# Rework of three waiting points: the bias-line store's queue, the order of the row gathers against the fold of squares, and the scheduling of the first norm on the vector engine

A Trainium2 kernel in raw Bass, reviewed for correctness before it was run.

## The reference

~~~python
import math
import jax, jax.numpy as jnp
from jax import lax
import numpy as np
D_MODEL = 2048
BATCH = 1
SEQ = 256
DEPTH = 1
HEAD_DIM = 128
A_Q_HEADS = 8
A_KV_HEADS = 2
A_GROUP = A_Q_HEADS // A_KV_HEADS
A_HALF_WINDOW = 128
B_PATTERNS = ((128, 1), (512, 4), (2048, 16))
B_GROUPS = 3
B_HEADS_PER_GROUP = 4
B_HEADS = B_GROUPS * B_HEADS_PER_GROUP
B_HALF_SPAN = 64
N_BUCKETS = 32
MAX_DISTANCE = 1024
N_ATTN_HEADS = A_Q_HEADS + B_HEADS
PEER_HEADS = 8
PEER_NKEYS = 128
PEER_EXPERTS = PEER_NKEYS * PEER_NKEYS
PEER_QDIM = 256
PEER_TOPK = 16
PEER_TOKEN_BLOCK = 128
EPS = 1e-6
A_Q_W = A_Q_HEADS * HEAD_DIM
A_KV_W = A_KV_HEADS * HEAD_DIM
B_W = B_HEADS * HEAD_DIM
B_OUT_W = B_HEADS_PER_GROUP * HEAD_DIM
IN_WIDTH = A_Q_W + 2 * A_KV_W + 3 * B_W + 2 * D_MODEL
kernel_name = "hybrid_gated_swa_dilated_peer"
def rms_norm(x, g):
    xf = x.astype(jnp.float32)
    y = xf * lax.rsqrt(jnp.mean(xf * xf, axis=-1, keepdims=True) + EPS)
    return (y * g.astype(jnp.float32)).astype(x.dtype)
def t5_bucket(rel):
    half = N_BUCKETS // 2
    max_exact = half // 2
    ret = jnp.where(rel > 0, half, 0)
    n = jnp.abs(rel)
    nf = jnp.maximum(n, 1).astype(jnp.float32)
    large = max_exact + (jnp.log(nf / max_exact) / math.log(MAX_DISTANCE / max_exact) * (half - max_exact)).astype(jnp.int32)
    large = jnp.minimum(large, half - 1)
    return ret + jnp.where(n < max_exact, n, large)
def banded_attention(q, k, v, half_w, dist_scale, bias_table, sink, with_lse):
    dt = q.dtype
    n, hk, g, l, hd = q.shape
    blk = half_w
    nb = -(-l // blk)
    pad = nb * blk - l
    q = jnp.pad(q, ((0, 0), (0, 0), (0, 0), (0, pad), (0, 0)))
    kp = jnp.pad(k, ((0, 0), (0, 0), (blk, blk + pad), (0, 0))).reshape(n, hk, nb + 2, blk, hd)
    vp = jnp.pad(v, ((0, 0), (0, 0), (blk, blk + pad), (0, 0))).reshape(n, hk, nb + 2, blk, hd)
    kb = jnp.concatenate([kp[:, :, :-2], kp[:, :, 1:-1], kp[:, :, 2:]], axis=3)
    vb = jnp.concatenate([vp[:, :, :-2], vp[:, :, 1:-1], vp[:, :, 2:]], axis=3)
    qb = q.reshape(n, hk, g, nb, blk, hd)
    s = jnp.einsum('nhgbqd,nhbkd->nhgbqk', qb, kb, preferred_element_type=jnp.float32) * (hd ** -0.5)
    delta = jnp.arange(3 * blk)[None, :] - blk - jnp.arange(blk)[:, None]
    bias = bias_table[t5_bucket(delta * dist_scale)].astype(jnp.float32)
    bias = jnp.transpose(bias, (2, 3, 0, 1))[:, :, None]
    kpos = jnp.arange(nb)[:, None] * blk - blk + jnp.arange(3 * blk)[None, :]
    valid = (jnp.abs(delta) <= half_w)[None] & ((kpos >= 0) & (kpos < l))[:, None, :]
    s = jnp.where(valid, s + bias, -jnp.inf)
    m = jnp.max(s, axis=-1)
    if sink is not None:
        sk = sink.astype(jnp.float32)[None, :, :, None, None]
        m = jnp.maximum(m, sk)
    p = jnp.exp(s - m[..., None])
    denom = jnp.sum(p, axis=-1)
    if sink is not None:
        denom = denom + jnp.exp(sk - m)
    o = jnp.einsum('nhgbqk,nhbkd->nhgbqd', p, vb.astype(jnp.float32)) / denom[..., None]
    o = o.reshape(n, hk, g, nb * blk, hd)[:, :, :, :l].astype(dt)
    if with_lse:
        lse = (m + jnp.log(denom)).reshape(n, hk, g, nb * blk)[..., :l]
        return o, lse
    return o, None
def to_strided(t, d):
    b, s, h, hd = t.shape
    return t.reshape(b, s // d, d, h, hd).transpose(0, 2, 3, 1, 4).reshape(b * d, h, s // d, hd)
def from_strided(t, b, d):
    _, h, l, hd = t.shape
    return t.reshape(b, d, h, l, hd).transpose(0, 3, 1, 2, 4).reshape(b, l * d, h, hd)
def mixer_windowed_gqa(q, k, v, bias_a, sink):
    b, s, _ = q.shape
    qh = q.reshape(b, s, A_KV_HEADS, A_GROUP, HEAD_DIM).transpose(0, 2, 3, 1, 4)
    kh = k.reshape(b, s, A_KV_HEADS, HEAD_DIM).transpose(0, 2, 1, 3)
    vh = v.reshape(b, s, A_KV_HEADS, HEAD_DIM).transpose(0, 2, 1, 3)
    o, _ = banded_attention(qh, kh, vh, A_HALF_WINDOW, 1,
                            bias_a.reshape(N_BUCKETS, A_KV_HEADS, A_GROUP),
                            sink.reshape(A_KV_HEADS, A_GROUP), False)
    return o.transpose(0, 3, 1, 2, 4).reshape(b, s, A_Q_W)
def mixer_dilated(q, k, v, bias_b):
    b, s, _ = q.shape
    gw = B_HEADS_PER_GROUP * HEAD_DIM
    outs, lses = [], []
    for gi in range(B_GROUPS):
        d = B_PATTERNS[gi][1]
        sl = slice(gi * gw, (gi + 1) * gw)
        qg = to_strided(q[..., sl].reshape(b, s, B_HEADS_PER_GROUP, HEAD_DIM), d)[:, :, None]
        kg = to_strided(k[..., sl].reshape(b, s, B_HEADS_PER_GROUP, HEAD_DIM), d)
        vg = to_strided(v[..., sl].reshape(b, s, B_HEADS_PER_GROUP, HEAD_DIM), d)
        tb = bias_b[:, gi * B_HEADS_PER_GROUP:(gi + 1) * B_HEADS_PER_GROUP][:, :, None]
        o, lse = banded_attention(qg, kg, vg, B_HALF_SPAN, d, tb, None, True)
        outs.append(from_strided(o[:, :, 0], b, d).astype(jnp.float32))
        lses.append(lse[:, :, 0].reshape(b, d, B_HEADS_PER_GROUP, s // d).transpose(0, 3, 1, 2).reshape(b, s, B_HEADS_PER_GROUP))
    w = jax.nn.softmax(jnp.stack(lses, axis=0), axis=0)
    o = jnp.sum(w[..., None] * jnp.stack(outs, axis=0), axis=0)
    return o.reshape(b, s, B_OUT_W).astype(q.dtype)
def peer_ffn(h, w_pq, sub_keys, expert_u, expert_v):
    b, s, d = h.shape
    t = h.reshape(b * s, d)
    n_tok = b * s
    q = (t @ w_pq).reshape(n_tok, PEER_HEADS, 2, PEER_QDIM // 2)
    sc = jnp.einsum('thcd,hckd->thck', q, sub_keys, preferred_element_type=jnp.float32)
    top_s, top_i = lax.top_k(sc, PEER_TOPK)
    cand_s = (top_s[:, :, 0, :, None] + top_s[:, :, 1, None, :]).reshape(n_tok, PEER_HEADS, PEER_TOPK * PEER_TOPK)
    cand_i = (top_i[:, :, 0, :, None] * PEER_NKEYS + top_i[:, :, 1, None, :]).reshape(n_tok, PEER_HEADS, PEER_TOPK * PEER_TOPK)
    best_s, best_j = lax.top_k(cand_s, PEER_TOPK)
    expert_idx = jnp.take_along_axis(cand_i, best_j, axis=-1)
    gate = jax.nn.softmax(best_s, axis=-1)
    nblk = n_tok // PEER_TOKEN_BLOCK
    def block_fn(args):
        tb, ib, gb = args
        u = expert_u[ib]
        a = jax.nn.gelu(jnp.einsum('thkd,td->thk', u, tb, preferred_element_type=jnp.float32), approximate=False)
        vv = expert_v[ib]
        return jnp.einsum('thk,thkd->td', (gb * a).astype(vv.dtype), vv)
    out = lax.map(block_fn, (t.reshape(nblk, PEER_TOKEN_BLOCK, d),
                             expert_idx.reshape(nblk, PEER_TOKEN_BLOCK, PEER_HEADS, PEER_TOPK),
                             gate.reshape(nblk, PEER_TOKEN_BLOCK, PEER_HEADS, PEER_TOPK)))
    return out.reshape(b, s, d).astype(h.dtype)
def setup_inputs(seed: int = 0) -> dict:
    key = jax.random.key(seed)
    ks = jax.random.split(key, 16)
    f32 = jnp.float32
    nrm = lambda k, shape, scale: jax.random.normal(k, shape, f32) * scale
    return {
        "x": nrm(ks[0], (BATCH, SEQ, D_MODEL), 1.0),
        "rel_bias": nrm(ks[1], (N_BUCKETS, N_ATTN_HEADS), 0.5),
        "norm_mix_g": 1.0 + nrm(ks[2], (DEPTH, D_MODEL), 0.01),
        "w_in": nrm(ks[3], (DEPTH, D_MODEL, IN_WIDTH), D_MODEL ** -0.5),
        "sink_a": nrm(ks[4], (DEPTH, A_Q_HEADS), 0.5),
        "w_oa": nrm(ks[5], (DEPTH, A_Q_W, D_MODEL), A_Q_W ** -0.5),
        "w_ob": nrm(ks[6], (DEPTH, B_OUT_W, D_MODEL), B_OUT_W ** -0.5),
        "w_out": nrm(ks[7], (DEPTH, D_MODEL, D_MODEL), D_MODEL ** -0.5),
        "norm_ffn_g": 1.0 + nrm(ks[8], (DEPTH, D_MODEL), 0.01),
        "peer_wq": nrm(ks[9], (DEPTH, D_MODEL, PEER_HEADS * PEER_QDIM), D_MODEL ** -0.5),
        "peer_keys": nrm(ks[10], (DEPTH, PEER_HEADS, 2, PEER_NKEYS, PEER_QDIM // 2), (PEER_QDIM // 2) ** -0.5),
        "peer_u": nrm(ks[11], (DEPTH, PEER_EXPERTS, D_MODEL), D_MODEL ** -0.5),
        "peer_v": nrm(ks[12], (DEPTH, PEER_EXPERTS, D_MODEL), PEER_HEADS ** -0.5),
        "norm_final_g": 1.0 + nrm(ks[13], (D_MODEL,), 0.01),
    }
def reference(x, rel_bias, norm_mix_g, w_in, sink_a, w_oa, w_ob, w_out, norm_ffn_g,
              peer_wq, peer_keys, peer_u, peer_v, norm_final_g):
    splits = [A_Q_W, A_KV_W, A_KV_W, B_W, B_W, B_W, D_MODEL, D_MODEL]
    bounds = [int(c) for c in np.cumsum(splits)[:-1]]
    bias_a = rel_bias[:, :A_Q_HEADS]
    bias_b = rel_bias[:, A_Q_HEADS:]
    for layer in range(DEPTH):
        h = rms_norm(x, norm_mix_g[layer])
        proj = jnp.einsum('bsd,de->bse', h, w_in[layer])
        qa, ka, va, qb, kb, vb, ga, gb = jnp.split(proj, bounds, axis=-1)
        ya = mixer_windowed_gqa(qa, ka, va, bias_a, sink_a[layer]) @ w_oa[layer]
        yb = mixer_dilated(qb, kb, vb, bias_b) @ w_ob[layer]
        merged = jax.nn.sigmoid(ga) * ya + jax.nn.sigmoid(gb) * yb
        x = x + merged @ w_out[layer]
        h = rms_norm(x, norm_ffn_g[layer])
        x = x + peer_ffn(h, peer_wq[layer], peer_keys[layer], peer_u[layer], peer_v[layer])
    return rms_norm(x, norm_final_g)
_drawn_inputs = setup_inputs
def setup_inputs(seed=0):
    import zlib
    import numpy as np
    out = dict(_drawn_inputs(seed))
    spreads = {}
    factors = {'norm_mix_g': 6.396, 'sink_a': 8.0, 'norm_ffn_g': 22.984, 'norm_final_g': 30.776}
    for name, (base, spread) in spreads.items():
        noise = np.random.default_rng([zlib.crc32(name.encode()), seed]).standard_normal(out[name].shape)
        drawn = base * np.exp(spread * noise) if base else spread * noise
        out[name] = __import__('jax').numpy.asarray(drawn.astype(out[name].dtype))
    for name, factor in factors.items():
        out[name] = (out[name] * factor).astype(out[name].dtype)
    return out
~~~

## The kernel before

This version passed the check below.

Parts that the change does not touch are left out, as marked.

~~~python
from contextlib import ExitStack
import numpy as np
import concourse.bass as bass
from concourse import mybir
F32 = mybir.dt.float32
F32R = mybir.dt.float32r
BF16 = mybir.dt.bfloat16
U32 = mybir.dt.uint32
ALU = mybir.AluOpType
ACT = mybir.ActivationFunctionType
AX = mybir.AxisListType
P = 128
T = 256
TT = T // P
D = 2048
KT = D // P
HD = 128
A_Q, A_KV = 8, 2
A_GROUP = A_Q // A_KV
B_G, B_S = 3, 4
B_H = B_G * B_S
HEADS = A_Q + B_H
B_PATTERNS = ((128, 1), (512, 4), (2048, 16))
N_BUCKETS, MAX_DISTANCE = 32, 1024
SCALE = HD ** -0.5
PH, NK, TOPK = 8, 128, 16
HC = 2 * PH
EPS = 1e-6
NEG = -1e30
LOWEST = -3.0e38
CW = 1024
RAW, LOS = 4, 2
BODY = 4
N_QK, N_V, N_GATE = A_Q + B_H + A_KV + B_H, A_KV + B_H, 2 * KT
CHUNKS = {"qk": 2 * N_QK, "v": 2 * N_V, "gate": 2 * N_GATE, "o": KT + KT // 2,
          "out": 2 * KT, "pq": 2 * HC, "u": 2 * NK, "down": 2 * NK}
BLOCKS = {"qk": N_QK, "v": N_V, "gate": N_GATE, "o": KT, "out": KT, "pq": HC, "u": NK}
# ... lines 38 to 44 left out
N_BIAS = 384
N_DELTA = 512
SLANT = 4
N_ROWS = N_BUCKETS + 1 + B_G
# ... lines 49 to 64 left out
def head_kinds():
    kinds = np.zeros((1 + B_G, HEADS), np.float32)
    kinds[0, :A_Q] = 1.0
    for g in range(B_G):
        kinds[1 + g, A_Q + g * B_S:A_Q + (g + 1) * B_S] = 1.0
    return kinds
UR = TT * PH + 6
U0 = UR + 2
J_KEPT = 2 * U0 - 1
S = 32
TD = T - S
COPIES = P // S
PICKS = PH * TOPK // COPIES
STEPS = 2 * PICKS
PAIRS = TD // 2
UG = U0 + PAIRS // BODY
SPREAD_BANKS = (2, 3, 4, 7)
SPREADS = len(SPREAD_BANKS)
# ... lines 83 to 87 left out
ROWS_AT = (20, 21, 22, 26)
ROW_BANKS = (2, 3, 4, 2)
HALF = CHUNKS["down"] // BODY // 2
ACTS = 4
INDEXED = UR - 2
PICK_AT = {1: {PH + 1: (0, 1, 2, 3), PH + 2: (4, 5, None, 6), PH + 3: (None, 7, None, 8), PH + 4: (None, None, None, 9),
# ... lines 94 to 97 left out
SOFT_AT = {1: ((PH + 1, 0), (PH + 1, 2), (PH + 3, 0), (PH + 3, 2), (PH + 4, 0)),
           0: ((2 * PH + 1, 0), (2 * PH + 1, 2), (2 * PH + 3, 0), (2 * PH + 4, 0), (2 * PH + 5, 0))}
EXP_AT = {1: PH + 2, 0: 2 * PH + 2}
PAIR_AT = ((2 * PH + 2, 2), (2 * PH + 2, 3))
WEIGHED = (STEPS - (UG - UR) - 2 * (CHUNKS["u"] // BODY - UG) + 1) // 2
def dots_of(it, s):
    if it < UG:
        return (it - UR,) if s == 3 and it >= UR else ()
    n = UG - UR + 2 * (it - UG) + s // 2
    return (n,) if s % 2 and n < STEPS else ()
def adds_of(c, half):
    first, apart = (2, 7 / 2) if half else ((WEIGHED + 2) * BODY, 11 / 4)
    return tuple(m for m in range(PICKS) if first + int(m * apart) == c)
O_ORDER = [("a", 0), ("b", 0), ("a", 1)]
for _n in range(1, KT // 2):
    O_ORDER += [("b", _n), ("a", 2 * _n), ("a", 2 * _n + 1)]
O_DONE = [()] * len(O_ORDER)
# ... lines 115 to 119 left out
BARE = 3
ATT_PARTS = ((0, 4), (4, 8), (8, A_Q + B_S - 1), (A_Q + B_S - 1, A_Q + B_S))
# ... lines 122 to 140 left out
def run(eng, body, name, *fs, steps=None, per=0, carried=(), carry=False, peel=1):
    count = CHUNKS[name] // BODY
    def late(it, s):
        for f, lag in fs:
            if s >= lag or not (isinstance(it, int) and it == 0):
                f(it, s - lag)
    def first(it, s):
# ... lines 148 to 172 left out
def build(nc, A, out):
    with ExitStack() as ctx:
        def sem(name):
            return ctx.enter_context(nc.semaphore(name))
        total = nc.sbuf_bytes_remaining // 32 * 32 - 32
        ctx.enter_context(nc.sbuf_tensor("slab", [P, total], mybir.dt.uint8))
        base = nc.sbuf_base - total
        KB = 1024
        RING, MOVE = base, base + 40 * KB
        ARENA = MOVE + 32 * KB
        MISC = ARENA + 128 * KB
# ... lines 184 to 192 left out
        def small(name, shape, dt=F32):
            n = int(np.prod(shape[1:])) * 4
            t = at(name, misc[0], shape, dt)
            misc[0] += -(-n // 32) * 32
# ... lines 197 to 210 left out
        gate_t = small("gate_t", [P, T])
        rstd_in = nc.alloc_sbuf_tensor_at("rstd_in", [P, T], F32, offset=one_at)
        one_i = small("one_i", [P, 2, P])
        one_j = [small(f"one_j{i}", [P, 2, P]) for i in range(2)]
# ... lines 215 to 219 left out
        gates = at("gates", ARENA + 48 * KB, [P, 2 * KT, T])
        bias = at("bias", ARENA + 80 * KB, [P, HEADS, N_BIAS])
        prob = at("prob", ARENA + 110 * KB, [P, 2, B_G, T])
        prob_t = at("prob_t", ARENA + 116 * KB, [P, B_G, TT, T])
# ... lines 224 to 228 left out
        rows_sb = at("rows_sb", ARENA + 116 * KB, [N_ROWS, N_DELTA])
        table_sb = at("table_sb", ARENA + 118 * KB, [N_ROWS, HEADS])
        line_sb = at("line_sb", ARENA + 110 * KB, [HEADS, N_DELTA])
        ssq = at("ssq", ARENA + 122 * KB, [P, T])
        mean = at("mean", ARENA + 123 * KB, [P, T])
        rstd = at("rstd", ARENA + 124 * KB, [P, T])
        work = at("work", ARENA + 125 * KB, [P, T])
        att = at("att", ARENA + 80 * KB, [P, A_Q + B_S, 2 * T], F32R)
        merged = [at(f"merged{i}", ARENA + (104 + i) * KB, [P, T]) for i in range(4)]
# ... lines 238 to 271 left out
        acc = at("acc", ARENA + 120 * KB, [P, D])
        idx = at("idx", MOVE + 31 * KB, [P, STEPS], U32)
        dots = at("dots", MOVE + 31 * KB + 256, [P, STEPS])
        gates_s = at("gates_s", MOVE + 31 * KB + 512, [P, PICKS])
        w_s = at("w_s", MOVE + 31 * KB + 640, [P, PICKS])
        fold = at("fold", MOVE + 31 * KB + 768, [P, S])
        x2 = at("x2", MOVE, [P, KT, T])
# ... lines 279 to 283 left out
        ps = [ctx.enter_context(nc.psum_tensor(f"ps{i}", [P, 512], F32)) for i in range(8)]
        line_dram = nc.dram_tensor("line_scratch", [HEADS * N_DELTA], F32)
        x1_dram = nc.dram_tensor("x1_scratch", [P, KT * T], F32)
# ... lines 287 to 296 left out
        settled = sem("settled")
        line_sum, line_ready, line_out = sem("line_sum"), sem("line_ready"), sem("line_out")
        rescaled = sem("rescaled")
        sq_ready, ssq_ready, ssq_sum = sem("sq_ready"), sem("ssq_ready"), sem("ssq_sum")
        inv_ready, root_ready = sem("inv_ready"), sem("root_ready")
        x_hi, halves_added = sem("x_hi"), sem("halves_added")
        move_ready = sem("move_ready")
# ... lines 304 to 319 left out
            sem("key_scores"), sem("score_ready"), sem("top_ready"), sem("top_kept"))
        best_ready, soft_ready, found_ready = sem("best_ready"), sem("soft_ready"), sem("found_ready")
        iota_ready, found_turned, experts_ready = sem("iota_ready"), sem("found_turned"), sem("experts_ready")
        act_ready, move_free = sem("act_ready"), sem("move_free")
        hs_ready, rows_turned, rows_kept, sel_in = sem("hs_ready"), sem("rows_turned"), sem("rows_kept"), sem("sel_in")
        e_ready, e_turned, idx_ready = sem("e_ready"), sem("e_turned"), sem("idx_ready")
        row_landed = [sem(f"row_landed{i}") for i in range(2)]
        dot_done, w_summed, w_gelu, w_ready, row_added = (
            sem("dot_done"), sem("w_summed"), sem("w_gelu"), sem("w_ready"), sem("row_added"))
        one_i_ready, one_j_ready, gates_spread = sem("one_i_ready"), sem("one_j_ready"), sem("gates_spread")
        gated, g_copied, multiplied = sem("gated"), sem("g_copied"), sem("multiplied")
        act_hi_ready, act_lo_ready = sem("act_hi_ready"), sem("act_lo_ready")
        ones_ready, tile_done, tile_added = sem("ones_ready"), sem("tile_done"), sem("tile_added")
        x2_in, x2_ready, x2_sq, sq_folded = sem("x2_in"), sem("x2_ready"), sem("x2_sq"), sem("sq_folded")
        x2_scaled, y_dve, y_out = sem("x2_scaled"), sem("y_dve"), sem("y_out")
        block = ctx.enter_context(nc.Block())
        def flat(ap):
            return ap.rearrange("p a t -> p (a t)")
        def pick1(t, i):
            return flat(t[:, bass.ds(i, 1), :])
        @block.sync
        def _(sp):
            def load(name, it, s, first=False):
                c = CHUNK0[name] + BODY * it + s
                if not first:
                    sp.wait_ge(lo_ready, c - RAW + 1)
                src = A["w_" + name][bass.ds(BODY * it + s, 1), :, :].rearrange("a p n -> p (a n)")
                sp.dma_start(raw[s][:], src).then_inc(raw_landed[s], 16)
            def load_x(q):
                sp.dma_start(x_t[:, 4 * q:4 * q + 4, :], A["x_t"][:, 4 * q:4 * q + 4, :]).then_inc(x_in[q], 16)
            sp.dma_start(g_mix[:], A["g_mix"]).then_inc(g_in, 16)
            load_x(0)
            load("qk", 0, 0, first=True)
            load_x(1)
            load_x(2)
            load("qk", 0, 1, first=True)
            load_x(3)
            load("qk", 0, 2, first=True)
            load("qk", 0, 3, first=True)
            sp.dma_start(rows_sb[:], A["bias_rows"]).then_inc(small_in, 16)
            sp.dma_start(table_sb[0:N_BUCKETS, :], A["rel_bias"]).then_inc(small_in, 16)
            sp.dma_start(table_sb[N_BUCKETS:N_ROWS, :], A["head_kinds"]).then_inc(small_in, 16)
            sp.dma_start(ident[:], A["ident"]).then_inc(const_in, 16)
            sp.dma_start(g_ffn[:], A["g_ffn"]).then_inc(const_in, 16)
            sp.dma_start(sinks[:], spread(A["sink_a"], A_Q)).then_inc(const_in, 16)
            sp.dma_start(g_final[:], A["g_final"]).then_inc(const_in, 16)
            for s in range(BODY):
                load("qk", 1, s)
            sp.wait_ge(line_ready, 1)
            sp.dma_start(line_dram.ap().rearrange("(h m) -> h m", h=HEADS), line_sb[:]).then_inc(line_out, 16)
            for s in range(BODY):
                load("qk", 2, s)
            sp.wait_ge(line_out, 16)
            for n in range(HEADS // SLANT):
                sp.dma_start(bias[:, n * SLANT:(n + 1) * SLANT, :], slant(line_dram, n * SLANT, SLANT)
                             ).then_inc(bias_in, 16)
                for s in range(BODY):
                    load("qk", n + 3, s)
            with sp.Fori(HEADS // SLANT + 3, CHUNKS["qk"] // BODY) as it:
                for s in range(BODY):
                    load("qk", it, s)
            for name in ("v", "gate"):
                with sp.Fori(0, CHUNKS[name] // BODY) as it:
                    for s in range(BODY):
                        load(name, it, s)
            with sp.Fori(0, 2) as it:
                for s in range(BODY):
                    load("o", it, s)
            sp.wait_ge(att_ready, 4)
            sp.dma_start(x_again[:], A["x_t"]).then_inc(x_again_in, 16)
            with sp.Fori(2, CHUNKS["o"] // BODY) as it:
                for s in range(BODY):
                    load("o", it, s)
            with sp.Fori(0, CHUNKS["out"] // BODY) as it:
                for s in range(BODY):
                    load("out", it, s)
            for s in range(BODY):
                load("pq", 0, s)
            sp.wait_ge(merged_lo, KT)
            sp.dma_start(keys_sb[:], A["keys"]).then_inc(keys_in, 16)
            for s in range(BODY):
                load("pq", 1, s)
            sp.wait_ge(x1_ready, KT)
            sp.dma_start(x1_dram.ap(), flat(x1[:])).then_inc(x1_out, 16)
            sp.dma_start(sel[:], A["sel"]).then_inc(sel_in, 16)
            sp.dma_start(fold[:], A["fold"]).then_inc(sel_in, 16)
            with sp.Fori(2, CHUNKS["pq"] // BODY) as it:
                for s in range(BODY):
                    load("pq", it, s)
            with sp.Fori(0, CHUNKS["u"] // BODY) as it:
                for s in range(BODY):
                    load("u", it, s)
            for it in range(2):
                for s in range(BODY):
                    load("down", it, s)
            sp.wait_ge(x1_out, 16)
            sp.wait_ge(move_free, 1)
            kept = x1_dram.ap().rearrange("p (k t) -> p k t", k=KT)
            with sp.Fori(2, 2 + KT // 2) as it:
                for s in range(BODY):
# ... lines 420 to 432 left out
        def _(pool):
# ... lines 434 to 447 left out
                    nc.gpsimd.tensor_copy(v_now[:, tt, :, :], vs[:, :, bass.ds(s, 1), :].rearrange("p g a d -> p g (a d)")
                                          ).then_inc(v_staged, 1)
            pool.wait_ge(x1_ready, KT)
            nc.gpsimd.iota(iota16[:], [[1, TOPK]], base=0, channel_multiplier=0,
                           allow_small_or_imprecise_dtypes=True).then_inc(iota_ready, 1)
            pool.wait_ge(rstd_done, 1)
            for q in range(4):
                part = slice(4 * q, 4 * q + 4)
                nc.gpsimd.tensor_tensor(xr[:, part, :], x1[:, part, :], rstd[:].unsqueeze(1).to_broadcast([P, 4, T]),
                                        ALU.mult).then_inc(xr_ready, 1)
            pool.wait_ge(xr_ready, 4)
            nc.gpsimd.tensor_tensor(hs4[:].rearrange("p k (q t) -> p k q t", q=COPIES),
                                    xr[:, :, TD:T].unsqueeze(2).to_broadcast([P, KT, COPIES, S]),
                                    g_ffn[:].unsqueeze(2).unsqueeze(3).to_broadcast([P, KT, COPIES, S]), ALU.mult
                                    ).then_inc(hs_ready, 1)
            def gather(table, n):
                if table == "u_rows" and n >= 2:
                    pool.wait_ge(dot_done, n - 1)
                if table == "w_down":
                    pool.wait_ge(dot_done, min(STEPS, STEPS - 1 + n))
                    if n >= 2:
                        pool.wait_ge(row_added, n - 1)
                lines = A[table].rearrange("c p n -> (c p) n") if table == "w_down" else A[table]
                nc.gpsimd.indirect_dma_start(rows[n % 2][:], None, lines,
                                             bass.IndirectOffsetOnAxis(ap=idx[:, n:n + 1], axis=0)
                                             ).then_inc(row_landed[n % 2], 16)
            pool.wait_ge(idx_ready, 1)
            gather("u_rows", 0)
            gather("u_rows", 1)
            pool.wait_ge(found_turned, 3)
            nc.gpsimd.iota(iota128[:], [[1, P]], base=0, channel_multiplier=0,
                           allow_small_or_imprecise_dtypes=True).then_inc(iota_ready, 1)
            pool.wait_ge(iota_ready, 2)
            pool.wait_ge(experts_ready, 2)
            gather("u_rows", 2)
            for n in range(PAIRS):
                if n % BODY == 2:
                    gather("u_rows", n // BODY + 3)
                if n >= 2:
                    pool.wait_ge(gates_spread, n - 1)
                for t in (2 * n, 2 * n + 1):
                    ins = nc.gpsimd.tensor_scalar(one_j[n % 2][:, t % 2, :], iota128[:], j_t[:, t:t + 1], gate_t[:, t:t + 1],
                                                  ALU.is_equal, ALU.mult)
                ins.then_inc(one_j_ready, 1)
            pool.wait_ge(gates_spread, PAIRS)
            nc.gpsimd.memset(ones[:], 1.0).then_inc(ones_ready, 1)
            for n in range(PAIRS // BODY + 3, STEPS):
                gather("u_rows", n)
            for n in range(PICKS + 2):
                gather("w_down", n)
            pool.wait_ge(x2_sq, 2)
            for n in (4, 2, 1):
                nc.gpsimd.tensor_tensor(sq2[:, 0:n, :], sq2[:, 0:n, :], sq2[:, n:2 * n, :], ALU.add).then_inc(sq_folded, 1)
                pool.wait_ge(sq_folded, {4: 1, 2: 2, 1: 3}[n])
            for n in range(PICKS + 2, STEPS):
                gather("w_down", n)
        @block.scalar
        def _(a):
            def hi_of(cb, it, s):
                slot = s % RAW
                a.wait_ge(raw_landed[slot], it * 16 + (cb // 4 + s // 4) * 16 + 16)
                a.wait_ge(chunk_used, it * BODY + cb + s + 1)
                nc.scalar.copy(hi[slot][:], raw[slot][:]).then_inc(hi_ready, 1)
            def upper_of(b, e, used, multiplied_to=None, w=T):
                a.wait_ge(chunk_used, used + RAW)
                if multiplied_to is not None:
                    a.wait_ge(multiplied, multiplied_to)
                a.wait_ge(block_summed, b + 1)
                nc.scalar.copy(upper[e][:, 0:w], ps[e][:, w:2 * w]).then_inc(upper_ready, 1)
            def body(name, it, after=None, used_by=None):
                c0, b0 = CHUNK0[name], BLOCK0[name]
                for s in range(BODY):
                    hi_of(c0, it, s + 2)
                    if name == "pq":
                        if s % 2:
                            n, e = it * 2 + s // 2, s // 2
                            a.wait_ge(chunk_used, it * BODY + c0 + s + 1 + RAW)
                            a.wait_ge(key_scores, n + 1)
                            nc.scalar.copy(query[e][:], ps[e][:, 0:T]).then_inc(block_summed, 1)
                    elif s % 2:
                        upper_of(it * 2 + b0 + s // 2, s // 2, it * BODY + c0 + s + 1,
                                 it * 2 + s // 2 - J_KEPT + 1 if used_by else None, TD if name == "u" else T)
                    if after:
                        after(it, s)
            for ring in (vn_ready, score_ready, top_kept):
                a.sem_inc(ring, 2)
            a.sem_inc(o_ready, 1)
            nc.scalar.preload_act_table(ACT.Sqrt)
            a.wait_ge(g_in, 16)
            for k in range(KT):
                if k % 4 == 0:
                    a.wait_ge(x_in[k // 4], 16)
                if k in (4, 8):
                    hi_of(0, 0, k // 4 - 1)
                nc.scalar.activation(move[:, k, 0:T], x_t[:, k, :], ACT.Copy, scale=g_mix[:, k:k + 1]).then_inc(x_hi, 1)
            def square_x(it, s):
                if s < 2:
                    for q in (2 * s, 2 * s + 1):
                        part = slice(4 * q, 4 * q + 4)
                        nc.scalar.activation(x_sq[:, part, :], x_t[:, part, :], ACT.Square).then_inc(sq_ready, 1)
            def line_and_root(it, s):
                if s == 1:
                    a.wait_ge(line_sum, 1)
                    nc.scalar.copy(line_sb[:], ps[6][0:HEADS, :]).then_inc(line_ready, 1)
                if s == 3:
                    a.wait_ge(inv_ready, 1)
                    nc.scalar.activation(rstd_in[:], work[:], ACT.Sqrt).then_inc(root_ready, 1)
            body("qk", 0, square_x)
            body("qk", 1, line_and_root)
            with a.Fori(2, CHUNKS["qk"] // BODY) as it:
                body("qk", it)
            def keep_v(it, s):
                if s % 2:
                    n, e = it * 2 + s // 2, s // 2 % 2
                    a.wait_ge(vt_turned, n + 3)
                    nc.scalar.copy(v_nat[:, :, bass.ds(n, 1), :].rearrange("p t a d -> p t (a d)"),
                                   ps[6 + e][:, 0:T].rearrange("p (t d) -> p t d", t=TT)).then_inc(vn_ready, 1)
            left = run(a, body, "v", (keep_v, 3), carry=True)
            def heads_a(h, s):
                if s == 0:
                    a.wait_ge(max_ready, h + 1)
                    for u in range(2):
                        nc.scalar.activation(prob[:, u, 0, :], prob[:, u, 0, :], ACT.Exp, bias=stat[:, u:u + 1],
                                             accum_out=stat[:, 2 + u:3 + u]).then_inc(exp_done, 1)
                    nc.scalar.activation(stat[:, 4:6], stat[:, 0:2], ACT.Exp, bias=sinks[:, bass.ds(h, 1)]
                                         ).then_inc(exp_done, 1)
                if s == 2:
                    a.wait_ge(prob_turned, h + 2)
                    nc.scalar.copy(prob_t[:, 0, :, :], ps[3][:].rearrange("p (k q) -> p k q", k=TT)).then_inc(prob_copied, 1)
                if s == 3:
                    a.wait_ge(pv_done, h + 1)
                    nc.scalar.copy(pick1(qk, h), ps[5][:, 0:T]).then_inc(o_ready, 1)
            body("gate", 0, lambda h, s: (carried_out(left, s), heads_a(h, s)))
            with a.Fori(1, A_Q) as h:
                body("gate", h, heads_a)
            def slot(s4, last=False):
                def heads_b(half):
                    def f(it, s):
                        if last and half == 1 and s < 3:
                            lo_, hi_ = ATT_PARTS[s]
                            if s == 0:
                                a.wait_ge(bias_used, 1)
                            nc.scalar.copy(att[:, lo_:hi_, 0:T], qk[:, lo_:hi_, :]).then_inc(att_hi, 1)
                        if half == 0 and s == 3:
                            a.wait_ge(max_ready, s4 + A_Q + 1)
                            for u in range(2):
                                nc.scalar.activation(prob[:, u, :, :], prob[:, u, :, :], ACT.Exp, bias=stat[:, u:u + 1],
                                                     accum_out=stat[:, 2 + u:3 + u]).then_inc(exp_done, 1)
                        if half == 1 and s == 2:
                            a.wait_ge(prob_turned, s4 + A_Q + 2)
                            for g in range(B_G):
                                nc.scalar.copy(prob_t[:, g, :, :], ps[2 + g][:].rearrange("p (k q) -> p k q", k=TT)
                                               ).then_inc(prob_copied, 1)
# ... lines 601 to 646 left out
            def root2(it, s):
                if it == 0 and s == 2:
                    nc.scalar.preload_act_table(ACT.Sqrt)
                if it == 1 and s == 0:
                    a.wait_ge(inv_ready, 2)
                    nc.scalar.activation(rstd[:], work[:], ACT.Sqrt).then_inc(root_ready, 1)
                if it == 2 and s == 2:
                    a.wait_ge(rstd_turned, 1)
# ... lines 655 to 763 left out
            def down(it, half, last=False, after=None):
                for s in range(BODY):
                    if not (last and s >= 2):
                        hi_of(CHUNK0["down"], it, s + 2)
                        if isinstance(it, int) and it == 0 and s == 0:
                            a.wait_ge(chunk_used, CHUNK0["down"] + RAW)
                        else:
# ... lines 771 to 816 left out
            for n in range(KT // 2, KT):
                a.wait_ge(x2_sq, n - KT // 2 + 3)
                scale_tile(n).then_inc(x2_scaled, 1)
                if n == KT - 2:
                    a.wait_ge(inv_ready, 3)
                    nc.scalar.activation(rstd2[:], work2[:], ACT.Sqrt).then_inc(root_ready, 1)
        @block.vector
        def _(v):
# ... lines 825 to 834 left out
            def normed_sum_of(b, bank, dst):
                v.wait_ge(upper_ready, b + 1)
                nc.vector.tensor_tensor(upper[bank][:], ps[bank][:, 0:T], upper[bank][:], ALU.add).then_inc(halves_added, 1)
                v.wait_ge(halves_added, b + 1)
                nc.vector.tensor_tensor(dst, upper[bank][:], rstd_in[:], ALU.mult).then_inc(block_summed, 1)
            def rsqrt_of(m, w, r, n):
                nc.vector.reciprocal(w, m).then_inc(inv_ready, 1)
                root_of(m, w, r, n)
            def root_of(m, w, r, n):
                v.wait_ge(root_ready, n)
                for o, x0, x1_ in ((w, r, r), (w, w, m)):
                    did(nc.vector.tensor_tensor(o, x0, x1_, ALU.mult))
                    wait()
                did(nc.vector.tensor_scalar(w, w, -0.5, 1.5, ALU.mult, ALU.add))
                wait()
                did(nc.vector.tensor_tensor(r, r, w, ALU.mult))
                wait()
            def settle():
                v.sem_inc(settled, 1)
            def body(name, it, after=None):
                for s in range(BODY):
                    lo_of(CHUNK0[name], it, s + 1)
                    if after:
                        after(it, s)
            v.sem_inc(block_summed, 2)
            v.sem_inc(top_ready, 2)
            v.sem_inc(sq_added, 2)
            v.sem_inc(multiplied, 2)
            nc.vector.memset(ones[:], 1.0).then_inc(consts, 1)
            v.wait_ge(g_in, 16)
            def x_lo(k):
                v.wait_ge(x_hi, k + 1)
                ins = nc.vector.scalar_tensor_tensor(out=move[:, k, T:2 * T], in0=x_t[:, k, :], scalar=g_mix[:, k:k + 1],
                                                     in1=move[:, k, 0:T].bitcast(F32), op0=ALU.mult, op1=ALU.subtract)
                if k % 4 == 3:
                    ins.then_inc(move_ready, 1)
            for k in range(4):
                x_lo(k)
            lo_of(0, 0, 0)
            for k in range(4, 8):
                x_lo(k)
            def rest_of_x(it, s):
                if not isinstance(it, int) or it:
                    return
                if s == 0:
                    for k in range(8, KT):
                        x_lo(k)
                if s == 2:
                    for q in range(2):
                        v.wait_ge(sq_ready, 2 * q + 2)
                        did(nc.vector.tensor_tensor(x_sq[:, 8 * q:8 * q + 4, :], x_sq[:, 8 * q:8 * q + 4, :],
                                                    x_sq[:, 8 * q + 4:8 * q + 8, :], ALU.add))
                if s == 3:
                    wait()
                    did(nc.vector.tensor_tensor(x_sq[:, 0:4, :], x_sq[:, 0:4, :], x_sq[:, 8:12, :], ALU.add))
                    wait()
                    nc.vector.tensor_tensor(x_sq[:, 0:2, :], x_sq[:, 0:2, :], x_sq[:, 2:4, :], ALU.add).then_inc(ssq_ready, 1)
            def norm1():
                v.wait_ge(ssq_sum, 1)
                did(nc.vector.tensor_scalar(mean[:], ps[5][:, 0:T], 1.0 / D, EPS, ALU.mult, ALU.add))
                wait()
                rsqrt_of(mean[:], work[:], rstd_in[:], 1)
                v.wait_ge(block_summed, BARE + 2)
                nc.vector.tensor_tensor(qk[:, 0:BARE, :], qk[:, 0:BARE, :],
                                        rstd_in[:].unsqueeze(1).to_broadcast([P, BARE, T]), ALU.mult).then_inc(rescaled, 1)
                v.sem_inc(halves_added, BARE)
            def keep_qk(it, s):
                if s % 2:
                    n = it * 2 + s // 2
                    if isinstance(n, int) and n < BARE:
                        sum_of("qk", n, s // 2 % 2, pick1(qk, n))
                    else:
                        normed_sum_of(n + BLOCK0["qk"], s // 2 % 2, pick1(qk, n))
                if s == 2 and isinstance(it, int) and it == 1:
                    norm1()
            left = run(v, body, "qk", (rest_of_x, 0), (keep_qk, 1), carry=True, peel=2)
            v.wait_ge(const_in, 16 * 4)
            did(nc.vector.tensor_scalar(neg_sinks[:], sinks[:], -1.0, None, ALU.mult))
            me.flat()
            def keep_vt(it, s):
                if s % 2:
                    n, e = it * 2 + s // 2, s // 2 % 2
                    v.wait_ge(vt_turned, n + 1)
                    normed_sum_of(n + BLOCK0["v"], e, v_t[e][:])
            left = run(v, body, "v", (keep_vt, 1), carried=left, carry=True)
            def biased(h, g, u, bank, off):
                rows = bias[:, bass.ds(h, 1), N_BIAS - off - T:N_BIAS - off]
                did(nc.vector.scalar_tensor_tensor(
                    out=prob[:, u, g, ::-1], in0=ps[bank][:, u * T:(u + 1) * T][:, ::-1], scalar=SCALE,
                    in1=flat(rows), op0=ALU.mult, op1=ALU.add))
            def keep_gate(it, s):
                if s % 2:
                    n = it * 2 + s // 2
                    normed_sum_of(n + BLOCK0["gate"], s // 2 % 2, pick1(gates, n))
            def divided(n, w):
                did(nc.vector.reciprocal(stat[:, 6:8], stat[:, 2:4]))
                wait()
                for u in range(2):
                    nc.vector.tensor_scalar(prob[:, u, 0:w, :], prob[:, u, 0:w, :], stat[:, 6 + u:7 + u], None, ALU.mult
                                            ).then_inc(prob_ready, 1)
            v.wait_ge(bias_in, 16 * (HEADS // SLANT))
            def heads_a(h, s):
                if isinstance(h, int):
                    carried_out(left, s)
                if s or not isinstance(h, int):
                    keep_gate(h, s - 1)
                if s == 0:
                    v.wait_ge(scores_done, h + 2)
                    v.wait_ge(prob_turned, h + 1)
                    for u in range(2):
                        biased(h, 0, u, 2, P - u * P)
                    wait()
                    did(nc.vector.tensor_reduce(stat[:, 0:2], prob[:, :, 0, :], AX.X, ALU.max, negate=True))
                    wait()
                    nc.vector.tensor_scalar(stat[:, 0:2], stat[:, 0:2], neg_sinks[:, bass.ds(h, 1)], None, ALU.min
                                            ).then_inc(max_ready, 1)
# ... lines 951 to 1059 left out
            def norm2(it, s):
                if it == 1 and s == 0:
                    v.wait_ge(ssq_sum, 2)
                    did(nc.vector.tensor_scalar(mean[:], ps[5][:, 0:T], 1.0 / D, EPS, ALU.mult, ALU.add))
                    wait()
                    nc.vector.reciprocal(work[:], mean[:]).then_inc(inv_ready, 1)
                if it == 1 and s == 1:
                    root_of(mean[:], work[:], rstd[:], 2)
                    v.sem_inc(rstd_done, 1)
            def split_h2(it, s):
# ... lines 1070 to 1159 left out
            def softmax_of(tt, step):
# ... lines 1161 to 1171 left out
                if step == 3:
                    did(nc.vector.reciprocal(total, total))
                if step == 4:
                    did(nc.vector.tensor_tensor(g, g, total.unsqueeze(2).to_broadcast(over), ALU.mult))
# ... lines 1176 to 1203 left out
            def dot_of(n):
                v.wait_ge(row_landed[n % 2], 16 * (n // 2 + 1))
                c = n // PICKS * CW
                nc.vector.tensor_tensor_reduce(rows[n % 2][:], rows[n % 2][:], h_rows[:, c:c + CW], 1.0, 0.0, ALU.mult, ALU.add,
                                               dots[:, n:n + 1]).then_inc(dot_done, 1)
# ... lines 1209 to 1278 left out
            def weights_at(it, s):
                if (it, s) == (WEIGHED, 1):
                    v.wait_ge(dot_done, STEPS)
                    nc.vector.tensor_tensor(w_s[:], dots[:, 0:PICKS], dots[:, PICKS:STEPS], ALU.add).then_inc(w_summed, 1)
                if (it, s) == (WEIGHED + 1, 1):
                    v.wait_ge(w_gelu, 1)
                    v.wait_ge(idx_ready, 1)
                    nc.vector.tensor_tensor(w_s[:], w_s[:], gates_s[:], ALU.mult).then_inc(w_ready, 1)
            def rows_at(it, s, half):
                for m in adds_of((it - HALF * half) * BODY + s, half):
                    n = half * PICKS + m
                    own = acc[:, half * CW:(half + 1) * CW]
                    v.wait_ge(row_landed[n % 2], 16 * (PICKS + n // 2 + 1))
                    if m == 0:
                        v.wait_ge(w_ready, 1)
# ... lines 1294 to 1334 left out
            wait()
            rsqrt_of(mean2[:], work2[:], rstd2[:], 3)
            v.sem_inc(rstd2_ready, 1)
            for q in range(4):
# ... lines 1339 to 1342 left out
        def _(pe):
# ... lines 1344 to 1409 left out
            def line_and_squares(it, s):
                if s == 0:
                    pe.wait_ge(small_in, 16 * 3)
                    nc.tensor.matmul(ps[6][0:HEADS, :], table_sb[:], rows_sb[:], start=True, stop=True).then_inc(line_sum, 1)
                if s == 2:
                    pe.wait_ge(consts, 1)
# ... lines 1416 to 1421 left out
            with pe.Fori(2, CHUNKS["qk"] // BODY) as it:
                body("qk", it)
            pe.wait_ge(line_ready, 1)
            pe.wait_ge(const_in, 16 * 4)
            def turn_v(it, s):
# ... lines 1427 to 1555 left out
            def spread_gates(it, s):
                n = (it - U0) * BODY
                pe.wait_ge(one_i_ready, n + (s + 1))
                pe.wait_ge(one_j_ready, n + (s + 1))
                if not (isinstance(it, int) and it == U0):
                    pe.wait_ge(gated, n + (s + 1 - SPREADS))
                for u in range(2):
# ... lines 1563 to 1616 left out
            def last_body(it, half):
                down_chunk(it, 0)
                pe.wait_ge(row_added, PICKS * (half + 1))
                for d in range(8):
                    nc.tensor.matmul(ps[d][:, 2 * TD:2 * TD + S], acc[:, (8 * half + d) * P:(8 * half + d + 1) * P], fold[:],
# ... lines 1622 to 1657 left out
            for d in range(5, 8):
                sum_squares(d)
def spread(ap, n):
    return bass.AP(ap.tensor, 0, [[0, P], [1, n]])
def slant(line, h, n):
    return bass.AP(line, h * N_DELTA + 1, [[1, P], [N_DELTA, n], [1, N_BIAS]])
# ... lines 1664 to 1676 left out
def kernel(**inputs):
# ... lines 1678 to 1685 left out
    arrays = {
# ... lines 1687 to 1691 left out
        "sel": np.ascontiguousarray(np.tile(np.eye(P, dtype=np.float32)[:, P - S:], (1, COPIES))),
        "fold": np.tile(np.eye(S, dtype=np.float32), (COPIES, 1)),
# ... lines 1694 to 1705 left out
        "u_rows": np.ascontiguousarray(f["peer_u"][0].reshape(NK, NK, 2, CW).transpose(2, 1, 0, 3).reshape(-1, CW)),
        "w_down": np.ascontiguousarray(f["peer_v"][0].reshape(NK, NK, 2, CW).transpose(2, 1, 0, 3).reshape(-1, P, CW)),
    }
    nc = bacc.Bacc("TRN2", target_bir_lowering=False, num_devices=1)
    aps = {k: nc.dram_tensor(k, a.shape, F32, kind="ExternalInput").ap() for k, a in arrays.items()}
    out = nc.dram_tensor("out", [P, KT, T], F32, kind="ExternalOutput").ap()
# ... lines 1712 to 1715 left out
~~~

## The change

The change removes stalls at three places. The bias line is stored to DRAM from the scalar engine's own DMA queue, so the sync queue goes on loading weights. All `w_down` gathers are issued before the pool engine folds the squares. The first norm's reciprocal is separated from the steps that need ScalarE's square root, so the vector engine does other work while the root is computed.

~~~diff
--- before.py
+++ after.py
@@ -364,10 +364,8 @@
             sp.dma_start(sinks[:], spread(A["sink_a"], A_Q)).then_inc(const_in, 16)
             sp.dma_start(g_final[:], A["g_final"]).then_inc(const_in, 16)
             for s in range(BODY):
                 load("qk", 1, s)
-            sp.wait_ge(line_ready, 1)
-            sp.dma_start(line_dram.ap().rearrange("(h m) -> h m", h=HEADS), line_sb[:]).then_inc(line_out, 16)
             for s in range(BODY):
                 load("qk", 2, s)
             sp.wait_ge(line_out, 16)
             for n in range(HEADS // SLANT):
@@ -492,16 +490,14 @@
             pool.wait_ge(gates_spread, PAIRS)
             nc.gpsimd.memset(ones[:], 1.0).then_inc(ones_ready, 1)
             for n in range(PAIRS // BODY + 3, STEPS):
                 gather("u_rows", n)
-            for n in range(PICKS + 2):
+            for n in range(STEPS):
                 gather("w_down", n)
             pool.wait_ge(x2_sq, 2)
             for n in (4, 2, 1):
                 nc.gpsimd.tensor_tensor(sq2[:, 0:n, :], sq2[:, 0:n, :], sq2[:, n:2 * n, :], ALU.add).then_inc(sq_folded, 1)
                 pool.wait_ge(sq_folded, {4: 1, 2: 2, 1: 3}[n])
-            for n in range(PICKS + 2, STEPS):
-                gather("w_down", n)
         @block.scalar
         def _(a):
             def hi_of(cb, it, s):
                 slot = s % RAW
@@ -548,8 +544,10 @@
             def line_and_root(it, s):
                 if s == 1:
                     a.wait_ge(line_sum, 1)
                     nc.scalar.copy(line_sb[:], ps[6][0:HEADS, :]).then_inc(line_ready, 1)
+                    a.wait_ge(line_ready, 1)
+                    nc.scalar.dma_start(line_dram.ap().rearrange("(h m) -> h m", h=HEADS), line_sb[:]).then_inc(line_out, 16)
                 if s == 3:
                     a.wait_ge(inv_ready, 1)
                     nc.scalar.activation(rstd_in[:], work[:], ACT.Sqrt).then_inc(root_ready, 1)
             body("qk", 0, square_x)
@@ -892,14 +890,18 @@
             def norm1():
                 v.wait_ge(ssq_sum, 1)
                 did(nc.vector.tensor_scalar(mean[:], ps[5][:, 0:T], 1.0 / D, EPS, ALU.mult, ALU.add))
                 wait()
-                rsqrt_of(mean[:], work[:], rstd_in[:], 1)
+                nc.vector.reciprocal(work[:], mean[:]).then_inc(inv_ready, 1)
+            def norm1_applied():
+                root_of(mean[:], work[:], rstd_in[:], 1)
                 v.wait_ge(block_summed, BARE + 2)
                 nc.vector.tensor_tensor(qk[:, 0:BARE, :], qk[:, 0:BARE, :],
                                         rstd_in[:].unsqueeze(1).to_broadcast([P, BARE, T]), ALU.mult).then_inc(rescaled, 1)
                 v.sem_inc(halves_added, BARE)
             def keep_qk(it, s):
+                if s == 3 and isinstance(it, int) and it == 1:
+                    norm1_applied()
                 if s % 2:
                     n = it * 2 + s // 2
                     if isinstance(n, int) and n < BARE:
                         sum_of("qk", n, s // 2 % 2, pick1(qk, n))
~~~

## The check

The check is the build for the chip, then a run in the instruction-level simulator with its race detector on. The run must end, and the outputs must be finite and agree with the reference within bounds. The ways it can end:

A. it passes
B. a data race: two accesses to the same memory (SBUF, PSUM or DRAM) that nothing orders, a PSUM bank conflict among them
C. a semaphore race: a wait that different increments can meet, or an increment or clear that is not ordered with a wait and can change what the wait sees
D. deadlock or hang: instructions wait on each other for ever, whether the build finds the cycle, the simulator stops, or the run times out
E. NaN or inf turns up in an output or on the way
F. wrong values: finite, but they differ from the reference by more than the check allows
G. a read of memory that was never written or still holds another tile's data, or an access out of bounds
H. the build refuses the kernel: no space, an operand or instruction that the hardware rules do not allow, or a check of the builder such as low-precision accumulation
I. the chip stops the program with an error

## The review, before the run

**First norm, the riskiest part.** `norm1` used to run in one piece at `s == 2`, `it == 1`. Now it stops after `reciprocal(...).then_inc(inv_ready, 1)`. The rest sits in `norm1_applied`, which is called only under `if s == 3 and isinstance(it, int) and it == 1`.

The question is which values of `s` reach `keep_qk`. It is registered as `(keep_qk, 1)`, and `late` calls `f(it, s - lag)`. `body` runs `s in range(BODY)`, which is 0..3, so `keep_qk` receives -1, 0, 1, 2. Trip 0 skips -1.

The other code agrees. `s // 2 % 2` and `n = it * 2 + s // 2` are written to work for negative `s`, and `heads_a` calls `keep_gate(h, s - 1)`.

The blocks come out as follows:
- `(0, 1)` gives n=0.
- `(1, -1)` gives n=1.
- `(1, 1)` gives n=2.
- `(2, -1)` gives n=3.

That matches `BARE = 3` with `peel=2`. The third trip is a hardware loop, so `it` is no int there. The step carried out of the phase belongs to its end (17 trips), not to trip 1. No call of `keep_qk` in the visible scheme has `it == 1` and `s == 3`, so `norm1_applied` would never be emitted.

Without it, three things are missing: the Newton step on `rstd_in`, `rescaled`, and `v.sem_inc(halves_added, BARE)`.

In the first looped trip, block 3 goes to `normed_sum_of`:
- It waits for `upper_ready` 4, which is met.
- It adds the halves and raises `halves_added` from 0 to 1.
- It then executes `v.wait_ge(halves_added, b + 1)`, which asks for 4.

The three padding increments were in the function that is not called. Only later vector instructions raise `halves_added`, and they stand behind this wait. VectorE stops, `lo_ready` and `block_summed` stop, and SP, PE and ScalarE block in turn. Wrong values from an unscaled `qk[:, 0:BARE]` are never reached.

ScalarE's side is intact: `a.wait_ge(inv_ready, 1)` is still met by the reciprocal, and the root is written. Nothing reads `rstd_in` before the stall.

**Bias line: safe.** The copy raises `line_ready`, and ScalarE waits for it before its DMA reads `line_sb`. SP still has `sp.wait_ge(line_out, 16)` before the `slant` reads, and one DMA supplies exactly 16. The bytes of `line_sb` are reused by `prob`. `prob` is first written after `bias_in`, which follows `line_out`. SP's loads of trip 2 depend only on `lo_ready` up to 8, so the move adds no cycle.

**Gathers and fold: plausible.** `PICKS` is 32 and `STEPS` is 64. The last gather, n=63, needs `row_added` 62. That is m=29 of the second half, at chunk 2 + int(101.5) = 103 of 128. The pool then waits for `x2_sq` 2, which belongs to the first half.

A cycle would need another engine to wait for `sq_folded` before chunk 103. The eight banks hold second-half sums in columns 0..479, which leaves no room for a 256-column sum of squares. That use should therefore come no earlier than `last_body`.

The old order also put the fold before the later row additions. If a hidden consumer of `sq2` relied on that instead of on `sq_folded`, a race would appear. It would come far later than the stall above.

**Rows ring: safe.** Each gather n ≥ 2 still waits for `row_added` n-1, so a slot of `rows` is not overwritten while it is being read. Counts on `row_landed` are unchanged.

**Shapes, dtypes, build.** No operand changes shape, dtype or address. The uncalled function is legal Python, so nothing is refused at build time.

The place that deserves the least trust is the guard `s == 3` in `keep_qk`, against a lag of 1.

Chances: A 4%, B 2%, C 1%, D 90%, E 0.5%, F 1.5%, G 0.5%, H 0.4%, I 0.1%.

Forecast: D.

## The result

The version deadlocked.

~~~text
DeadlockException: Deadlock detected!
simulate(): machine quiescent with 5 timeline(s) still parked — deadlock:
  core 0 I-10249: parked on SemWait { wait: SyncWait { sync_type: semaphore, id: 118, ant_name: Some("block_summed"), wait_mode: sem_ge_reg, wait_value: None, wait_reg: Some("PE_tmp_10245") }, receive_overhead_ns: 12 }
  core 0 I-14100: parked on SemWait { wait: SyncWait { sync_type: semaphore, id: 132, ant_name: Some("halves_added"), wait_mode: sem_ge_reg, wait_value: None, wait_reg: Some("DVE_tmp_4930") }, receive_overhead_ns: 11 }
  core 0 I-1885: parked on SemWait { wait: SyncWait { sync_type: semaphore, id: 116, ant_name: Some("chunk_used"), wait_mode: sem_ge_reg, wait_value: None, wait_reg: Some("Activation_tmp_1881") }, receive_overhead_ns: 4 }
  core 0 I-203: parked on SemWait { wait: SyncWait { sync_type: semaphore, id: 115, ant_name: Some("lo_ready"), wait_mode: sem_ge_imm, wait_value: Some(11), wait_reg: None }, receive_overhead_ns: 0 }
  core 0 I-775: parked on SemWait { wait: SyncWait { sync_type: semaphore, id: 125, ant_name: Some("rescaled"), wait_mode: sem_ge_imm, wait_value: Some(1), wait_reg: None }, receive_overhead_ns: 8 }
  Core 0: DVE waits for an instruction of its own.
  The program has branches, so an instruction said to be still to come may never run.
  Core 0: DVE is stuck at I-14100 (FusedRegOps, just before kernel.py:837): halves_added (Sem132) is 1 and must be >= 4. DVE I-4933 (TensorTensor, kernel.py:835) adds 1 on each pass of its loop, and DVE is stuck in that loop at I-14100; 18 more instructions would add to it.
  Core 0: PL is stuck at I-775 (EventSemaphore): rescaled (Sem125) is 0 and must be >= 1. Nothing found on this core adds to it.
  Core 0: SP is stuck at I-203 (DMACopy, kernel.py:347): lo_ready (Sem115) is 10 and must be >= 11. DVE I-4929 (TensorTensor, kernel.py:828) adds 1 on each pass of its loop, and DVE is stuck in that loop at I-14100; 610 more instructions would add to it.
  Core 0: PE is stuck at I-10249 (RegisterAlu, just before kernel.py:1351): block_summed (Sem118) is 5 and must be >= 6. DVE I-4935 (TensorTensor, kernel.py:837) would add 1, but comes 1 instruction after I-14100, where DVE is stuck; 182 more instructions would add to it.
  Core 0: ACT is stuck at I-1885 (RegisterAlu, just before kernel.py:512): chunk_used (Sem116) is 14 and must be >= 16. PE I-10225 (Matmult, kernel.py:1357) adds 1 on each pass of its loop, and PE is stuck in that loop at I-10249; 147 more instructions would add to it.
~~~

## The repair

A later version passed the same check. Against the failing version:

~~~diff
--- before.py
+++ after.py
@@ -893,29 +893,29 @@
                 wait()
                 nc.vector.reciprocal(work[:], mean[:]).then_inc(inv_ready, 1)
             def norm1_applied():
                 root_of(mean[:], work[:], rstd_in[:], 1)
                 v.wait_ge(block_summed, BARE + 2)
                 nc.vector.tensor_tensor(qk[:, 0:BARE, :], qk[:, 0:BARE, :],
                                         rstd_in[:].unsqueeze(1).to_broadcast([P, BARE, T]), ALU.mult).then_inc(rescaled, 1)
                 v.sem_inc(halves_added, BARE)
             def keep_qk(it, s):
-                if s == 3 and isinstance(it, int) and it == 1:
+                if s == -1 and isinstance(it, int) and it == 2:
                     norm1_applied()
                 if s % 2:
                     n = it * 2 + s // 2
                     if isinstance(n, int) and n < BARE:
                         sum_of("qk", n, s // 2 % 2, pick1(qk, n))
                     else:
                         normed_sum_of(n + BLOCK0["qk"], s // 2 % 2, pick1(qk, n))
                 if s == 2 and isinstance(it, int) and it == 1:
                     norm1()
-            left = run(v, body, "qk", (rest_of_x, 0), (keep_qk, 1), carry=True, peel=2)
+            left = run(v, body, "qk", (rest_of_x, 0), (keep_qk, 1), carry=True, peel=3)
             v.wait_ge(const_in, 16 * 4)
             did(nc.vector.tensor_scalar(neg_sinks[:], sinks[:], -1.0, None, ALU.mult))
             me.flat()
             def keep_vt(it, s):
                 if s % 2:
                     n, e = it * 2 + s // 2, s // 2 % 2
                     v.wait_ge(vt_turned, n + 1)
                     normed_sum_of(n + BLOCK0["v"], e, v_t[e][:])
             left = run(v, body, "v", (keep_vt, 1), carried=left, carry=True)
~~~

## Which parts matter

Each of these was run through the same check:

- only the part of the repair at lines 902 to 902 (from `if s == 3 and isinstance(it, int) and it == 1:`) of the failing version: deadlocked, as before
- only the part of the repair at lines 912 to 912 (from `left = run(v, body, "qk", (rest_of_x, 0), (keep_qk, 1), carry=True, pe`) of the failing version: deadlocked, as before

## Why

**The fault.** The change split `norm1`. Its second half, `norm1_applied`, is called from one place only:

`if s == 3 and isinstance(it, int) and it == 1:`

`keep_qk` is registered as `(keep_qk, 1)`, and `late` calls `f(it, s - lag)`. `body` supplies `s` from 0 to 3, so `keep_qk` gets -1, 0, 1 and 2. The slot that would be step 3 of trip 1 arrives as step -1 of trip 2. The guard is never true, so three things are never emitted: the root steps, the scaling of `qk[:, 0:BARE, :]` that raises `rescaled`, and `v.sem_inc(halves_added, BARE)`.

The tool confirms the omission: `rescaled (Sem125) is 0 and must be >= 1. Nothing found on this core adds to it.`

**How VectorE stops.** Blocks 0, 1 and 2 go through `sum_of`. Block 3 comes from `n = it * 2 + s // 2` with it = 2 and s = -1, and goes to `normed_sum_of`. In code order there are three steps:
1. The add at line 835 raises `halves_added` from 0 to 1.
2. `v.wait_ge(halves_added, b + 1)` asks for 4.
3. The multiply at line 837 raises `block_summed`.

The waiter is step 2. In the printed code every later increment of `halves_added` stands behind it on the same engine, hence `DVE waits for an instruction of its own`. The missing three are exactly `BARE`.

The counts fix the place. `lo_ready` is 10:
- one comes from `lo_of(0, 0, 0)`;
- eight come from trips 0 and 1;
- one comes from step 0 of trip 2, just before `keep_qk(2, -1)`.

`block_summed` is 5, the initial 2 plus blocks 0 to 2.

**The other engines.**
- PE waits for `block_summed` 6, which line 837 would supply one instruction after VectorE's stuck wait.
- SP waits for `lo_ready` 11. By `c - RAW + 1` that is chunk 14, step 2 of `load("qk", n + 3, s)` with n = 0. The increment belongs to the next `lo_of`, which is behind VectorE's wait.
- ScalarE waits for `chunk_used` 16, which PE's loop would raise.
- Pool waits for `rescaled`, which no instruction raises. It would stay parked even if VectorE went on.

**The repair.** Two lines are needed together.
- The guard becomes `s == -1 ... it == 2`, a pair that `late` can produce. It stands ahead of the block 3 code in the same call, so `halves_added` is 3 before line 835 makes it 4. The wait for `block_summed` `BARE + 2` = 5 is already covered.
- `peel=3` unrolls trip 2, so that `it` is a Python int there.

The run of each part decides this. The guard alone deadlocked: with `peel=2`, trip 2 is inside the hardware loop and `isinstance(it, int)` is false. `peel=3` alone deadlocked: `s` still never equals 3. Together they restore the missing instructions, so they cure the fault and do not merely silence the check.

**Unrelated.** The bias-line store on ScalarE's queue and the reordered `w_down` gathers are unchanged in the passing version. SP's stop at chunk 14 also lies after `sp.wait_ge(line_out, 16)`, so that wait had been met in the failing run.

**Not settled.** How the value 14 of `chunk_used` is composed is in lines left out, as is Pool's wait for `rescaled`; the 16 is `used + RAW` in `upper_of`, at step 3 of trip 2. The parts' runs say only "deadlocked, as before", not at which instruction. Whether the split saves time is not shown.

## On a chip

Yes, a chip would hang too: the increments are absent from the emitted program, so `halves_added` can never reach 4 and `rescaled` never reaches 1. This rests on the code and on the Trainium skill page "Debugging Trainium Hangs", which lists unsatisfiable semaphore waits among the causes of kernel hangs. It was not run on a chip.

## The review in hindsight

The review was right in both letter and cause. The deciding step was to list the arguments that reach the callback, "`keep_qk` receives -1, 0, 1, 2", instead of reading `s == 3` against `range(BODY)`. It then carried the missing function through to a number: `halves_added` at 1 with 4 demanded at block 3 in the first looped trip. The tool printed the same two values. It also placed the stall before any wrong value from the unscaled `qk[:, 0:BARE]` could matter.

One engine is missing from its chain. It names SP, PE and ScalarE as blocking in turn, but Pool is parked too, on `rescaled`. The review listed `rescaled` among the lost increments; the wait is in lines left out, so this is no fault of reading.

It did not go on to say that moving the guard to -1 would also need one more peeled trip, though its own remark that in the third trip "`it` is no int there" contains that point.

## What to carry to other kernels

When code is moved into a callback that runs with a lag, list the (trip, step) pairs the driver really passes. A lag of 1 over four steps gives -1 to 2, and the last step of one trip appears as -1 of the next. A guard with `isinstance(it, int)` also needs that trip to be unrolled, so check the guard against the peel count. After splitting a function, confirm that every semaphore increment in it is still emitted and, where the same engine waits on it, comes before the first wait that counts on it.
